# A change to a kernel

A Trainium2 kernel in raw Bass. Each change is traced through the code before it is run; then its result is given, and at the end why.

## The inputs

From the reference program:

~~~python
D_MODEL = 1024
BATCH = 1
SEQ = 128
DEPTH = 1
DEC_BATCH = 1
DEC_SEQ = 1024
PAST_LEN = 128
GRID_W = 64
D_MIX = D_MODEL
D_HY = D_MIX // 2
D_ML = D_MIX - D_HY
ML_HEADS = 4
ML_HD = D_ML // ML_HEADS
CHUNK = 128
HY_BANDS = 16
HY_EMB = 2 * HY_BANDS + 1
HY_FFN = 64
HY_DECAY_TARGET = 1e-2
HY_FAST_DECAY_PCT = 0.3
HY_SLOW_DECAY_PCT = 1.5
HY_MIN_DECAY = math.log(HY_DECAY_TARGET) / HY_SLOW_DECAY_PCT
HY_MAX_DECAY = math.log(HY_DECAY_TARGET) / HY_FAST_DECAY_PCT
D_FF = 2816
N_GATES = 4 * ML_HEADS
N_IN = 3 * D_HY + 4 * D_ML + N_GATES
N_MOD = 6 * D_MODEL
EPS = 1e-6
F32 = jnp.float32
kernel_name = 'hyena_mlstm_prefix_diffusion_step'
~~~

The reference program's inputs, by name, type and shape:

~~~text
x_prompt: float32 [1, 128, 1024]
x_sample: float32 [1, 1024, 1024]
state_mlstm_C: float32 [1, 1, 2, 4, 128, 128]
state_mlstm_n: float32 [1, 1, 2, 4, 128]
state_mlstm_m: float32 [1, 1, 2, 4]
c: float32 [1, 1024]
c_ctx: float32 [1024]
ada_w: float32 [1, 1024, 6144]
ada_b: float32 [1, 6144]
norm_mix_w: float32 [1, 1024]
w_in: float32 [1, 1024, 3600]
b_gate: float32 [1, 16]
hy_conv_w: float32 [1, 3, 1536]
hy_conv_b: float32 [1, 1536]
hy_filt_w1: float32 [1, 33, 64]
hy_filt_b1: float32 [1, 64]
hy_filt_w2: float32 [1, 64, 64]
hy_filt_b2: float32 [1, 64]
hy_filt_w3: float32 [1, 64, 64]
hy_filt_b3: float32 [1, 64]
hy_filt_w4: float32 [1, 64, 1024]
hy_freq: float32 [1, 64]
hy_bias: float32 [1, 512]
ml_conv_w: float32 [1, 3, 1024]
ml_conv_b: float32 [1, 1024]
ml_norm_w: float32 [1, 512]
w_out: float32 [1, 1024, 1024]
norm_ffn_w: float32 [1, 1024]
ffn_w_up: float32 [1, 1024, 5632]
ffn_conv_w: float32 [1, 3, 3, 5632]
ffn_conv_b: float32 [1, 5632]
ffn_w_down: float32 [1, 2816, 1024]
final_norm_w: float32 [1024]
~~~

## The kernel

This version passes the check below. Parts that the changes do not touch are left out, as marked.

~~~python
import math
from contextlib import ExitStack
import numpy as np
import concourse.bass as bass
from concourse import mybir
F32 = mybir.dt.float32
F32R = mybir.dt.float32r
ALU = mybir.AluOpType
ACT = mybir.ActivationFunctionType
P = 128
D = 1024
KD = D // P
LS, LP = 1024, 128
T = LS + LP
NB, BW = 3, 384
assert NB * BW == T
DH = 512
CH = DH // P
HEADS, HD = 4, 128
# ... lines 20 to 24 left out
UNIT = 2048
NT = T // P
ROWS = 64
PK = HEADS * NT
# ... lines 29 to 56 left out
def constants():
# ... lines 58 to 70 left out
    for kt in range(2):
        rows = slice(P * kt, P * kt + P)
        for a in range(2):
            for r in range(4):
                for b in range(2):
                    fwd_units[kt, :, a, r, b, :] = turn[a][r][rows, P * b:P * b + P].T
                inv_units[r % 2, :, r // 2, a, kt, :] = turn[a][r][rows] * (2.0 / 2048)
    fwd_units = fwd_units.reshape(2, P, UNIT)
    inv_units = inv_units.reshape(2, P, UNIT)
# ... lines 80 to 82 left out
    ident = np.eye(P)
# ... lines 84 to 86 left out
    return {n: np.ascontiguousarray(a, dtype=np.float32) for n, a in dict(
        k_z=zT, k_decay=decay, k_fwd=fwd_units, k_inv=inv_units, k_prompt=prompt,
        k_ident=ident, k_mask=mask).items()}
class Chain:
    def __init__(self, eng, sem):
        self.eng, self.sem, self.n = eng, sem, 0
# ... lines 93 to 96 left out
class WeightRing:
    def __init__(self, nc, ph, mem, used_at, ahead=0, first=0):
        self.nc, self.mem, self.ahead, self.first = nc, mem, ahead, first
# ... lines 100 to 105 left out
    def raw(self, u):
        return self.mem["w_raw"][:, self.slot(u), :]
# ... lines 108 to 111 left out
    def load(self, sp, u, src, view=None):
# ... lines 113 to 116 left out
    def split_hi(self, act, u, n=UNIT):
# ... lines 118 to 120 left out
        self.nc.scalar.activation(self.hi(u)[:, 0:n], self.raw(u)[:, 0:n], ACT.Copy).then_inc(self.hi_done, 1)
    def split_lo(self, pool, u, n=UNIT):
# ... lines 123 to 131 left out
def load_forward(sp, ring, io, u, at=0):
    if u == 0:
        ring.load(sp, at, io["k_prompt"], lambda r: r[:, 0:4 * P])
    else:
        ring.load(sp, at + u, io["k_fwd"][u - 1])
def forward_width(u):
    return 4 * P if u == 0 else UNIT
def load_w_out(sp, ring, io, u, at=0):
# ... lines 140 to 175 left out
    def sem(self, name):
        self.sems.append(self.sem_ctx.enter_context(self.nc.semaphore(f"{self.name}_{name}")))
        return self.sems[-1]
# ... lines 179 to 181 left out
class RowNorm:
    def __init__(self, nc, io, ph):
        self.nc, self.io = nc, io
# ... lines 185 to 204 left out
    def mean(self, dve, g):
        s = slice(3 * g, 3 * g + 3)
        dve.wait_ge(self.summed, 3 * g + 3)
        self.nc.vector.tensor_scalar(self.mean_sq[:, s], self.sum_sq[:, s], 1.0 / D, EPS, ALU.mult, ALU.add).then_inc(self.means, 1)
    def take_root(self, act, g):
        s = slice(3 * g, 3 * g + 3)
        act.wait_ge(self.means, g + 1)
        self.nc.scalar.activation(self.root[:, s], self.mean_sq[:, s], ACT.Sqrt).then_inc(self.roots, 1)
    def scale(self, dve, g):
        s = slice(3 * g, 3 * g + 3)
# ... lines 215 to 222 left out
PROMPT = slice(LS + GAP, WT)
# ... lines 224 to 231 left out
def project_and_hyena(nc, io, mem, dram, x, h_hi, h_lo, stage, first_memory):
# ... lines 233 to 236 left out
    with Phase(nc, "hyf") as mid:
# ... lines 238 to 242 left out
        c_hi = mid.sb("c_hi", [P, UNIT // 2], F32R)
        c_lo = mid.sb("c_lo", [P, UNIT // 2], F32R)
    with Phase(nc, "hyi") as late:
        i_hi = late.sb("i_hi", [P, 2, UNIT], F32R)
        i_lo = late.sb("i_lo", [P, 2, UNIT], F32R)
# ... lines 248 to 257 left out
    with Phase(nc, "proj") as ph:
        ps, par = mem["psum"], mem["par"]
# ... lines 260 to 278 left out
        silued = ph.sem("silu_done")
        scaled = ph.sem("key_scaled")
        stored = [ph.sem(f"stored{i}") for i in range(ST)]
# ... lines 282 to 288 stand in the diff
        sums_done = ph.sem("sums_done")
        odd = ph.sem("odd_copied")
# ... lines 291 to 327 left out
        ends, after, starts = chunks[:, 0:2, :], chunks[:, 2, :], chunks[:, 3, :]
        start, end, wc, m0 = (small[:, i:i + 1] for i in range(4))
        DIRS = (slice(0, PK), slice(64, 64 + PK))
        ROWS_OF = (slice(0, HEADS), slice(32, 32 + HEADS))
# ... lines 332 to 347 left out
        def kind(n):
            what, b, u = items[n]
            if what != "block":
                return what
# ... lines 352 to 380 left out
        def raw(u):
            return mem["w_raw"][:, 0, :]
# ... lines 383 to 406 left out
        for r in range(8):
            parts[12 + 2 * (r // 2), 2 * (r % 2)] = ("sums", r)
# ... lines 409 to 413 left out
        def part_at(n, i):
            return parts.get((n, i), (None, 0))
        def hv_stage(c):
            return stage_of(hv_items[c])
        def constant_raw(h):
            if h == 0:
                return mem["w_raw"][:, 1, 0:4 * P]
# ... lines 421 to 428 stand in the diff
        def by_two(a):
            return a[:].rearrange("p a c -> p (a c)").rearrange("p (t c) -> p t c", c=DH)
        blk = ph.block()
        @blk.sync
        def _(sp):
# ... lines 434 to 438 left out
            def store(n):
                what, b, u = items[n]
# ... lines 441 to 460 left out
            def load_spectrum(kt):
                if kt < 0:
                    sp.wait_ge(gated, CH)
                    sp.dma_start(by_two(ks)[:, 0:2], dram["kt_prompt"]).then_inc(k_in, 16)
                else:
                    sp.wait_ge(folded, kt + 1)
                    sp.dma_start(ks[:], dram["kt"][kt]).then_inc(k_in, 16)
            def store_spectrum(kt):
                sp.wait_ge(folded, kt + 2)
                if kt < 0:
                    sp.dma_start(dram["yp"], by_two(vs)[:, 0:2]).then_inc(spectrum_out, 16)
                else:
                    sp.dma_start(dram["ys"][kt], tiles(kt)[0][:]).then_inc(spectrum_out, 16)
            def load_inverse(e):
                if e:
                    sp.wait_ge(i_lo_done, e)
                else:
                    sp.wait_ge(c_lo_done, 9)
                if e == 0:
                    sp.dma_start(mem["w_raw"][:, 1, 0:2 * P], io["k_prompt"][:, 2 * P:4 * P]).then_inc(i_in, 16)
                else:
                    sp.dma_start(mem["w_raw"][:, 1, :], io["k_inv"][e - 1]).then_inc(i_in, 16)
            def load_y(g):
# ... lines 484 to 492 left out
                for kt in range(2):
                    src = dram["ys"][2 * kt + c // 2]
                    sp.dma_start(dst[:, kt], src[:, 4 * p:4 * p + 4, (c % 2) * P:(c % 2 + 1) * P]).then_inc(y_in, 16)
# ... lines 496 to 510 left out
            def gate_transfers(n):
# ... lines 512 to 545 left out
                if n == 31:
                    sp.wait_ge(gate_exp, 4)
                    for i, src in enumerate((g_top, g_inter)):
                        for d in range(2):
# ... lines 550 to 557 stand in the diff
                        c0 = units[u + 2]
# ... lines 559 to 578 stand in the diff
                if n in (21, 22):
                    load_inverse(n - 20)
                if 21 <= n <= 28:
# ... lines 582 to 586 left out
                if n == 30:
                    weights_ready(sp, 13)
                    sp.wait_ge(i_lo_done, 3)
                    for i in range(2):
                        sp.dma_start(cols(mem["w_raw"][:, i, :], 256), io["w_out"][0, :, 256 * i:256 * i + 256]
                                     .rearrange("(k p) c -> p k c", p=P)).then_inc(w_out_in, 16)
# ... lines 593 to 598 stand in the diff
            total = count(len(items) - 1, *STORED)
            for i in range(ST):
                sp.wait_ge(stored[i], 32 * ((total - i + ST - 1) // ST))
        @blk.gpsimd
        def _(pool):
# ... lines 604 to 617 left out
            def split_constants_lo(h):
                pool.wait_ge(c_hi_done, h + 1)
                n = constant_width(h)
                nc.gpsimd.tensor_tensor(c_lo[:, 0:n], constant_raw(h), c_hi[:, 0:n].bitcast(F32), ALU.subtract).then_inc(c_lo_done, 1)
            def constants_between(n, i):
                what, r = part_at(n, i)
                if what == "prompt":
                    split_constants_lo(1)
                if what == "sums" and r < 7:
                    split_constants_lo(r + 2)
            for n in range(len(items)):
# ... lines 629 to 636 left out
                if kind(n) == "k":
                    pool.wait_ge(silued, count(n, "q", "k"))
                    nc.gpsimd.tensor_scalar(stage_of(n), stage_of(n), HD ** -0.5, 0.0, ALU.mult, ALU.add).then_inc(scaled, 1)
# ... lines 640 to 643 left out
            nc.gpsimd.tensor_tensor(mem["w_lo"][:, 1, :], mem["w_raw"][:, 1, :], mem["w_hi"][:, 1, :].bitcast(F32), ALU.subtract)
        @blk.tensor
        def _(pe):
            def norm_chunk(n):
# ... lines 648 to 650 left out
                for i, t in enumerate(GROUPS[g]):
                    last = nc.tensor.transpose(ps[:, 6 + n % 2, i * P:(i + 1) * P], x[:, t, k * P:(k + 1) * P], mem["ident"][:])
# ... lines 653 to 676 left out
            def turn(c):
# ... lines 678 to 680 left out
                for j in range(8):
                    s0 = j // 2 + 512 * (j % 2)
                    last = nc.tensor.transpose(ps[:, 6 + j // 4, (j % 4) * P:(j % 4 + 1) * P], hv_stage(c)[:, s0:s0 + 509:4],
                                               mem["ident"][:])
                last.then_inc(v_turned, 1)
            def turn_prompt(c):
                pe.wait_ge(v_lo_done, 2 * c + 1)
                nc.tensor.transpose(ps[:, 6, 0:P], hv_stage(c)[:, PROMPT], mem["ident"][:]).then_inc(v_turned, 1)
            def sums(h):
                pe.wait_ge(c_lo_done, h + 1)
# ... lines 691 to 701 left out
                sine, half = (h - 1) % 2, (h - 1) // 2 % 2
                on = slice(half * (DH // 2), (half + 1) * (DH // 2))
# ... lines 704 to 710 left out
            def transform_back(g):
# ... lines 712 to 726 left out
                else:
# ... lines 728 to 730 left out
                    pairs = [(a, kt) for a in range(2) for kt in range(2)]
# ... lines 732 to 736 left out
            def convolution(n, i):
                what, j = part_at(n, i)
                if what == "turn":
                    turn(j)
                elif what == "turn_prompt":
                    turn_prompt(j)
                elif what == "prompt":
                    sums(0)
                elif what == "sums":
                    sums(j + 1)
                elif what == "back":
                    transform_back(j)
            for n in range(2, len(items)):
                what, b, u = items[n]
                wait_slot(pe, n)
                if what == "gates":
# ... lines 753 to 756 left out
                if what == "block":
# ... lines 758 to 776 left out
        def _(act):
            def split_unit_hi(u):
                if u >= 2:
                    act.wait_ge(loaded, 16 * (u - 1))
                nc.scalar.activation(mem["w_hi"][:, split_at(u), :], raw(u), ACT.Copy).then_inc(w_hi_done, 1)
            for n in range(CHUNKS):
                g, k = n // KD, n % KD
                act.wait_ge(full_done, n + 1)
                nc.scalar.activation(columns(h_hi[:, k, :], g), chunk(n), ACT.Copy).then_inc(hi_done, 1)
                if n == 13:
                    split_unit_hi(1)
            act.wait_ge(gw_in, 16 * 8)
# ... lines 789 to 795 stand in the diff
                nc.scalar.activation(c_hi[:, 0:n], constant_raw(h), ACT.Copy).then_inc(c_hi_done, 1)
            def split_inverse_hi(e):
# ... lines 798 to 804 left out
                nc.scalar.activation(i_hi[:, slot, 0:n], mem["w_raw"][:, 1, 0:n], ACT.Copy).then_inc(i_hi_done, 1)
            def split_y_hi(g):
# ... lines 807 to 809 left out
                nc.scalar.activation(y_hi[:], y_raw[:], ACT.Copy).then_inc(y_hi_done, 1)
            def convolution(n, i):
                what, j = part_at(n, i)
                if what in ("turn", "turn_prompt"):
                    step = 2 * j + (what == "turn_prompt")
                    act.wait_ge(v_turned, step + 1)
                    cut = slice(j * P, (j + 1) * P)
                    if what == "turn":
                        src = ps[:, 6:8, :].rearrange("p b (t c) -> p (b t) c", c=P)
                        nc.scalar.activation(v_hi[:, 0:8, cut], src, ACT.Copy).then_inc(v_hi_done, 1)
                    else:
                        nc.scalar.activation(v_hi[:, 8, cut], ps[:, 6, 0:P], ACT.Copy).then_inc(v_hi_done, 1)
                        if j == CH - 1:
                            split_constants_hi(0)
                elif what == "prompt":
                    split_constants_hi(1)
                elif what == "sums":
# ... lines 827 to 831 left out
                    nc.scalar.activation(by_two(tiles(j // 2)[0])[:, 2 * (j % 2) + 1, :], ps[:, 7, :], ACT.Copy).then_inc(odd, 1)
                elif what == "back":
                    act.wait_ge(back, j + 1)
                    if j == 0:
                        nc.scalar.activation(conv_p[:], ps[:, 6, :], ACT.Copy).then_inc(kept, 1)
                    elif j <= CH:
                        nc.scalar.activation(even[:, j - 1, :], ps[:, 6 + j % 2, :], ACT.Copy).then_inc(kept, 1)
# ... lines 839 to 865 left out
            for n in range(len(items)):
# ... lines 867 to 882 left out
                elif k == "tokens":
                    wait_stage_free(act, n)
                    slot = ps[:, 3 * (n % 2):3 * (n % 2) + 3, 0:256]
                    nc.scalar.activation(stage_of(n)[:, 0:768].rearrange("p (t c) -> p t c", c=256), slot,
                                         ACT.Copy if units[u] < OOFF else ACT.Sigmoid).then_inc(evac, 1)
# ... lines 888 to 899 left out
                if n == len(items) - 2:
                    act.wait_ge(w_out_in, 32)
                    nc.scalar.activation(mem["w_hi"][:, 1, :], mem["w_raw"][:, 1, :], ACT.Copy).then_inc(w_out_hi, 1)
        @blk.vector
        def _(dve):
# ... lines 905 to 938 left out
            def combine_sums(r):
                sums = by_two(tiles(r // 2)[0])
                top, low = sums[:, 2 * (r % 2), :], sums[:, 2 * (r % 2) + 1, :]
# ... lines 942 to 948 stand in the diff
                dve.wait_ge(spectrum_out, 16 * (at_ + 1))
                butterflies(step, tt, x[:], t[:])
                dve.wait_ge(k_in, 16 * (at_ + 2))
                ka, kb, va, vb = ks[:, 0:4], ks[:, 4:8], x[:, 0:4], x[:, 4:8]
                step.do(tt(t[:, 0:4], vb, kb, ALU.mult))
# ... lines 954 to 959 stand in the diff
                step.do(tt(x[:, 0:4], first, second, ALU.add))
                step.do(tt(x[:, 4:8], first, second, ALU.subtract))
                a, b = x[:, 0:3:2], x[:, 1:8:6]
                step.do(tt(t[:, 0:3:2], a, b, ALU.add))
                step.do(tt(t[:, 1:4:2], a, b, ALU.subtract))
                a, b = x[:, 4:7:2], x[:, 3:6:2]
                step.do(tt(t[:, 4:8:3], a, b, ALU.add))
                step.do(tt(t[:, 5:7], a, b, ALU.subtract))
                dve.sem_inc(folded, 1)
            def split_inverse_lo(e):
                dve.wait_ge(i_hi_done, e + 1)
                slot, n = INVERSE[e]
                tt(i_lo[:, slot, 0:n], mem["w_raw"][:, 1, 0:n], i_hi[:, slot, 0:n].bitcast(F32), ALU.subtract).then_inc(i_lo_done, 1)
# ... lines 973 to 990 left out
            def convolution(n, i):
                what, j = part_at(n, i)
                if what in ("turn", "turn_prompt"):
                    dve.wait_ge(v_hi_done, 2 * j + 1 + (what == "turn_prompt"))
                    cut = slice(j * P, (j + 1) * P)
                    if what == "turn":
# ... lines 997 to 1000 left out
                elif what == "prompt":
                    prompt_products()
# ... lines 1003 to 1009 stand in the diff
                    if j > CH:
                        finish(j - 1 - CH)
# ... lines 1012 to 1020 left out
            def gate_parts(n):
# ... lines 1022 to 1042 left out
                if n == 27:
# ... lines 1044 to 1046 left out
                    for d, on in enumerate(ROWS_OF):
                        sample, prompt = slice(0, NT - 1), slice(NT - 1, NT)
                        first, rest, before = (0, slice(1, 8), slice(0, 7)) if d == 0 else (7, slice(0, 7), slice(1, 8))
# ... lines 1050 to 1065 left out
                if n == 31:
                    dve.wait_ge(gate_exp, 4)
                    nc.vector.tensor_scalar_mul(g_diag, mem["ident"][:], wc[:, 0:1]).then_inc(gate_diag, 1)
            for n in range(len(items)):
# ... lines 1070 to 1080 left out
                turning = part_at(n, 2)[0] == "turn"
# ... lines 1082 to 1085 left out
                stt(out=out, in0=src[:, 0:WT], scalar=w[0], in1=out, op0=ALU.mult, op1=ALU.add).then_inc(tap_done, 1)
                dve.wait_ge(tap_done, c)
                stt(out=out, in0=src[:, 2:WT + 2], scalar=w[2], in1=out, op0=ALU.mult, op1=ALU.add).then_inc(conved, 1)
# ... lines 1089 to 1094 stand in the diff
ROUND = 12582912.0
FW = DH + LP
def modulation_and_taps(nc, io, mem, k_hi, k_lo):
# ... lines 1098 to 1101 left out
    with Phase(nc, "filt") as ph:
        rows = ph.sb("rows", [P, 6, P])
        cond = ph.sb("cond", [P, KD, 2])
        ada = ph.sb("ada", [P, RING, UNIT])
# ... lines 1106 to 1156 left out
        ps, par = mem["psum"], mem["par"]
# ... lines 1158 to 1173 left out
        n_rows = len(small) + 5
# ... lines 1175 to 1177 left out
        part_at = [range(sum(sizes[:i]), sum(sizes[:i + 1])) for i in range(len(sizes))]
        assert sum(sizes) == PARTS
        def positions_of(j):
            if j == NT - 1:
                return 0, slice(DH, FW)
            r, half = j // 2, j % 2
            return half, slice(r, r + 509, 4)
        def forward_raw(u):
            return mem["w_raw"][:, u % 2, 0:forward_width(u)]
        blk = ph.block()
        @blk.sync
        def _(sp):
            sp.dma_start(mem["ident"][:], io["k_ident"]).then_inc(ident_in, 16)
            sp.dma_start(h[:], io["k_z"]).then_inc(mlp_in, 16)
            sp.wait_ge(wide_zero, 1)
            for src, i, n in layer_w:
                for half in range(2):
                    at_ = 64 * half
# ... lines 1196 to 1201 left out
            for p in range(PARTS):
                if p >= RING:
                    sp.wait_ge(part_done, p - RING + 1)
                r0, c0 = P * (p % KD), UNIT * (p // KD)
                sp.dma_start(ada[:, p % RING, :], io["ada_w"][0, r0:r0 + P, c0:c0 + UNIT]).then_inc(ada_in[p % RING], 16)
                if p == 0:
                    for half in range(2):
                        sp.dma_start(w4[64 * half:64 * half + 64, :], io["hy_filt_w4"][0]).then_inc(w4_in, 16)
# ... lines 1210 to 1213 left out
            sp.dma_start(forward_raw(0), io["k_prompt"]).then_inc(forward_in[0], 16)
            sp.dma_start(forward_raw(1), io["k_fwd"][0]).then_inc(forward_in[1], 16)
# ... lines 1216 to 1236 left out
        def _(pe):
# ... lines 1238 to 1243 left out
            def turn_rows(i):
                bank, at_ = row_place[i]
                nc.tensor.transpose(ps[:, bank, at_ * P:(at_ + 1) * P], rows[:, i, :], mem["ident"][:]).then_inc(par_t, 1)
            def turn_group(g):
# ... lines 1248 to 1252 left out
                for b in range(4):
                    last = nc.tensor.transpose(ps[:, mod_bank(g), b * P:(b + 1) * P], part_rows[:, g % 2, b * P:(b + 1) * P],
                                               mem["ident"][:])
                last.then_inc(mod_turned, 1)
            def ada_parts(group):
                for p in part_at[group]:
# ... lines 1259 to 1274 left out
            for layer in range(1, 3):
                mlp_layer(layer)
                if layer == 2:
                    pe.wait_ge(rows_in, 16 * n_rows)
# ... lines 1279 to 1284 left out
            for j in range(NT):
                if j >= 2:
                    pe.wait_ge(tapped, 2 * (j - 1))
                half, at_ = positions_of(j)
                on = slice(64 * half, 64 * half + 64)
# ... lines 1290 to 1304 left out
        def _(act):
# ... lines 1306 to 1316 left out
            def copy_group(g):
# ... lines 1318 to 1321 left out
                for side in range(SIDES):
                    on = slice(32 * side, 32 * side + 2)
                    nc.scalar.activation(part_rows[on, g % 2, :], ps[on, ADA_BANK + g % 2, :], ACT.Copy).then_inc(group_copied, 1)
            for layer in range(3):
# ... lines 1326 to 1329 left out
                if layer == 1:
                    act.wait_ge(w4_done, 2)
                    nc.scalar.activation(w4_hi, w4_pm[:], ACT.Copy).then_inc(w4_split, 1)
            act.wait_ge(sin_done, 6)
            nc.scalar.activation(h_hi[:], h[:], ACT.Copy).then_inc(h_split, 1)
            for j in range(NT):
# ... lines 1336 to 1339 left out
                nc.scalar.activation(k_hi[:, :, j, :], summed[:, j % 2], ACT.Copy).then_inc(k_hi_done, 1)
# ... lines 1341 to 1346 left out
            for u in range(2):
                act.wait_ge(forward_in[u], 16)
                n = forward_width(u)
                nc.scalar.activation(mem["w_hi"][:, u, 0:n], forward_raw(u), ACT.Copy).then_inc(forward_hi, 1)
# ... lines 1351 to 1435 left out
def filter_spectra(nc, io, mem, dram, x_hi, x_lo, norm, stage):
    STEPS4 = [(kt, half) for kt in range(2) for half in range(2)]
    HC2 = DH // 2
    with Phase(nc, "kt") as ph:
# ... lines 1440 to 1453 left out
        ps = mem["psum"]
# ... lines 1455 to 1460 left out
        def _(sp):
# ... lines 1462 to 1468 left out
            for n in range(4):
                sp.wait_ge(spec_done, n + 1)
                sp.dma_start(dram["kt"][n], spec[:, n % 2]).then_inc(spec_out[n % 2], 16)
# ... lines 1472 to 1481 left out
        def _(pe):
# ... lines 1483 to 1490 left out
            for g in range(12):
                kt, half = STEPS4[g // 3]
                ring.ready(pe, kt + 1)
                wh, wl = halves(kt + 1)
# ... lines 1495 to 1498 left out
                on = slice(HC2 * half, HC2 * half + HC2)
# ... lines 1500 to 1510 left out
        def _(act):
            ring.split_hi(act, 2)
            for g in range(12):
# ... lines 1514 to 1519 left out
                nc.scalar.activation(low_part(g).rearrange("p a c -> p (a c)"), pair(g)[:, 1, :], ACT.Copy).then_inc(odd, 1)
# ... lines 1521 to 1560 left out
def phase_mlstm(nc, io, mem, dram):
    HC = HEADS
    with Phase(nc, "mlstm") as outer:
        q = outer.sb("q", [P, HC, T])
        hacc = outer.sb("h", [P, NT, HC, HD])
        C = outer.sb("C", [P, 2, 8, HD + 1])
        sum_sq = outer.sb("sum_sq", [P, NT, HC])
        chunk_scan(nc, io, mem, dram, q, hacc, C, sum_sq)
        mlstm_output(nc, io, mem, dram, hacc, C, q, sum_sq)
def chunk_scan(nc, io, mem, dram, q, hacc, C, sum_sq):
    ps = mem["psum"]
# ... lines 1572 to 1575 left out
    E = HD + 1
    RB = 3
    order = []
    for un in units:
        if un[1] not in order:
            order.append(un[1])
    first_unit = {c: min(n for n, un in enumerate(units) if un[1] == c) for c in order}
    second_unit = {c: max(n for n, un in enumerate(units) if un[1] == c) for c in order}
# ... lines 1584 to 1591 left out
    with Phase(nc, "scan") as ph:
# ... lines 1593 to 1596 left out
        kn = ph.sb("k_tok", [P, NT, HC, HD])
        v = ph.sb("v", [P, NT, HC, HD + 1])
        c_rows = ph.sb("c_rows", [P, 8, HD])
        n_rows = ph.sb("n_rows", [8, HD])
# ... lines 1601 to 1607 left out
        square = ph.sb("square", [P, HC, HD])
# ... lines 1609 to 1611 left out
        c_in = ph.sem("state_in")
# ... lines 1613 to 1618 left out
        c_turned = ph.sem("state_transposed")
        c_copied = ph.sem("state_copied")
# ... lines 1621 to 1634 left out
        B_S, B_N, B_C = 0, 2, 6
        blk = ph.block()
        def heads(bank):
            return ps[:, bank, :].rearrange("p (h d) -> p h d", h=HC)
# ... lines 1639 to 1647 left out
        def keys_before(n):
            return sum(1 for c in order if first_unit[c] <= n)
        @blk.sync
        def _(sp):
            def load_chunk(c):
                tok = slice(c * P, (c + 1) * P)
                sp.dma_start(k[:, :, tok], dram["k"][:, :, tok].rearrange("h p t -> p h t")).then_inc(chunk_in[c], 16)
                sp.dma_start(q[:, :, tok], dram["q"][:, :, tok].rearrange("h p t -> p h t")).then_inc(chunk_in[c], 16)
                sp.dma_start(v[:, c, :, 0:HD], dram["v"][c].rearrange("p (h d) -> p h d", h=HEADS)).then_inc(chunk_in[c], 16)
            def load_rows(n):
                d, c, s, up = units[n]
                if n >= RB:
                    sp.wait_ge(top_done, n - RB + 1)
                    sp.wait_ge(qw_done, n - RB + 1)
# ... lines 1662 to 1678 stand in the diff
            def scores(n):
                d, c, s, up = units[n]
                tok = slice(c * P, (c + 1) * P)
# ... lines 1682 to 1686 left out
                for h in range(HC):
                    ins = nc.tensor.matmul(heads(B_S + n % 2)[:, h, :], k[:, h, tok], q[:, h, tok], start=True, stop=True)
                ins.then_inc(score, 1)
            def turn_keys(c, bank):
                pe.wait_ge(chunk_in[c], 48)
                for h in range(HC):
                    ins = nc.tensor.transpose(heads(bank)[:, h, :], k[:, h, c * P:(c + 1) * P], mem["ident"][:])
                ins.then_inc(k_turned, 1)
            for i, src in enumerate((0, 1, 2)):
# ... lines 1696 to 1707 stand in the diff
                if n + 1 < N:
                    scores(n + 1)
                pe.wait_ge(prob_done, n + 1)
                if n + 1 < N and n >= 1 and is_first(n + 1):
                    turn_keys(units[n + 1][1], B_S + n % 2)
                if n == 0:
# ... lines 1714 to 1721 stand in the diff
                if updates_upto_same(n):
                    pe.wait_ge(state_done, updates_upto_same(n))
                for h in range(HC):
# ... lines 1725 to 1730 stand in the diff
                    pe.wait_ge(k_copied, keys_before(n))
                    if j >= 1:
                        pe.wait_ge(state_done, j)
                    for h in range(HC):
                        ins = nc.tensor.matmul(wide(B_C, h), kn[:, c, h, :], wv[:, j % 2, h, :], start=True, stop=True)
                    ins.then_inc(state_mm, 1)
        @blk.gpsimd
        def _(pool):
# ... lines 1739 to 1745 left out
            nc.gpsimd.memset(v[:, :, :, HD:HD + 1], 1.0).then_inc(ones_set, 1)
            nc.gpsimd.memset(C[:, 0], 0.0).then_inc(cleared, 1)
# ... lines 1748 to 1769 left out
        def _(act):
            def copy_keys(i):
                act.wait_ge(k_turned, i + 1)
                c = order[i]
                bank = 1 if i == 0 else B_S + (first_unit[c] - 1) % 2
                nc.scalar.activation(kn[:, c], heads(bank), ACT.Copy).then_inc(k_copied, 1)
# ... lines 1776 to 1793 left out
            def set_h(n):
                act.wait_ge(den_done, n + 1)
                num = B_N + 2 * (n % 2)
                for h in range(HC):
                    ins = nc.scalar.activation(hacc[:, units[n][1], h, :], wide(num, h)[:, 0:HD], ACT.Copy,
                                               scale=den[:, n % 2, h:h + 1])
                ins.then_inc(set_done, 1)
            act.wait_ge(col_done, 1)
            decays(0)
            copy_keys(0)
# ... lines 1804 to 1810 stand in the diff
                    copy_keys(order.index(units[n + 1][1]))
                if n + 2 < N:
                    decays(n + 2)
# ... lines 1814 to 1819 left out
        def _(dve):
            step = Chain(dve, step_sem)
            tt, stt = nc.vector.tensor_tensor, nc.vector.scalar_tensor_tensor
            def probabilities(n):
# ... lines 1824 to 1827 left out
                tt(prob[:, n % 2], heads(B_S + n % 2), dec[:, n % 2], ALU.mult).then_inc(prob_done, 1)
            dve.wait_ge(col_turned, 1)
            step.do(nc.vector.tensor_copy(col[:].rearrange("p a b -> p (a b)"), ps[:, 2, 0:3 * P]))
            nc.vector.tensor_copy(wcb[:], ps[:, 2, 3 * P:4 * P]).then_inc(col_done, 1)
# ... lines 1832 to 1839 stand in the diff
                    probabilities(n + 1)
                if up:
                    j, r0 = updates_before(n), 4 * d
                    dve.wait_ge(state_mm, j + 1)
                    for h in range(HC):
                        r = 64 * d + NT * h + c
                        ins = stt(out=C[:, s, r0 + h, :], in0=C[:, s, r0 + h, :], scalar=wcb[:, r:r + 1],
                                  in1=wide(B_C, h), op0=ALU.mult, op1=ALU.add)
# ... lines 1848 to 1851 left out
                sums = ps[:, num:num + 2, 0:2 * E].rearrange("p b (h e) -> p b h e", h=2)[:, :, :, HD]
                dn = den[:, n % 2]
                step.do(nc.vector.tensor_copy(dn.rearrange("p (b h) -> p b h", b=2), sums))
# ... lines 1855 to 1861 left out
                for h in range(HC):
                    ins = stt(out=hacc[:, c, h, :], in0=wide(num, h)[:, 0:HD], scalar=dn[:, h:h + 1], in1=hacc[:, c, h, :],
# ... lines 1864 to 1866 left out
def mlstm_output(nc, io, mem, dram, hacc, C, stage, ss):
    ps = mem["psum"]
    HC = HEADS
    with Phase(nc, "mout") as ph:
        o = ph.sb("o", [P, NT, HC, HD])
        c_out = ph.sb("c_out", [P, 8, HD])
        n_out = ph.sb("n_out", [8, HD])
# ... lines 1874 to 1886 left out
        def _(sp):
# ... lines 1888 to 1893 left out
            for t in range(0, NT, 3):
                sp.wait_ge(cp, t + 3)
                at_ = slice(t * P, (t + 3) * P)
# ... lines 1897 to 1899 left out
        def _(pool):
            pool.wait_ge(w_out_hi, 1)
            nc.gpsimd.tensor_tensor(mem["w_lo"][:, 0, :], mem["w_raw"][:, 0, :], mem["w_hi"][:, 0, :].bitcast(F32), ALU.subtract)
        @blk.tensor
        def _(pe):
            for i in range(2):
                for h in range(HC):
                    ins = nc.tensor.transpose(ps[:, 4 + i, h * P:(h + 1) * P], C[:, 0, 4 * i + h, 0:HD], mem["ident"][:])
            nc.tensor.transpose(ps[0:8, 6, 0:P], C[:, 0, :, HD], mem["ident"][:]).then_inc(c_tr, 1)
            for t in range(NT):
# ... lines 1910 to 1912 left out
                for h in range(HC):
                    ins = nc.tensor.transpose(ps[:, t % 4, h * P:(h + 1) * P], hacc[:, t, h, :], mem["ident"][:])
                ins.then_inc(tr, 1)
        @blk.scalar
        def _(act):
            act.wait_ge(c_tr, 1)
            for i in range(2):
                nc.scalar.activation(c_out[:, 4 * i:4 * i + 4, :].rearrange("p h d -> p (h d)"), ps[:, 4 + i, :], ACT.Copy)\
                  .then_inc(c_cp, 1)
            nc.scalar.activation(n_out[:], ps[0:8, 6, 0:P], ACT.Copy).then_inc(c_cp, 1)
            nc.scalar.activation(mem["w_hi"][:, 0, :], mem["w_raw"][:, 0, :], ACT.Copy).then_inc(w_out_hi, 1)
# ... lines 1924 to 1926 left out
            for t in range(NT):
                act.wait_ge(tr, t + 1)
                for h in range(HC):
                    ins = nc.scalar.activation(stage[:, h, t * P:(t + 1) * P], ps[:, t % 4, h * P:(h + 1) * P], ACT.Copy,
# ... lines 1931 to 1933 left out
        def _(dve):
            step = Chain(dve, step_sem)
            tt = nc.vector.tensor_tensor
            nc.vector.tensor_scalar(ss[:], ss[:], 1.0 / HD, EPS, ALU.mult, ALU.add).then_inc(mean, 1)
            dve.wait_ge(root, 1)
            step.do(nc.vector.reciprocal(ss[:], ss[:]))
            for t in range(NT):
                step.do(tt(hacc[:, t], hacc[:, t], ss[:, t, :].unsqueeze(2).broadcast_to([P, HC, HD]), ALU.mult))
# ... lines 1942 to 1969 left out
def ffn_norm(nc, mem, x, mean_sq, h_hi, h_lo):
    AFFINE_ON_DVE, LO_ON_DVE = (1, 5, 7), (2, 6)
    ps = mem["psum"]
    with Phase(nc, "norm2") as ph:
# ... lines 1974 to 2018 left out
        def _(act):
            nc.scalar.activation(root[:], mean_sq[:], ACT.Sqrt).then_inc(root_done, 1)
            for k in range(KD):
# ... lines 2022 to 2025 left out
                nc.scalar.activation(h_hi[:, k, :], full[:, k % 3, :], ACT.Copy).then_inc(hi_done, 1)
# ... lines 2027 to 2032 left out
        def _(dve):
# ... lines 2034 to 2036 left out
            for t in range(NT):
                nc.vector.tensor_scalar_mul(diag[:, t, :], mem["ident"][:], rstd[:, t:t + 1]).then_inc(diag_done, 1)
# ... lines 2039 to 2050 left out
def output_projection(nc, io, mem, dram, x, mean_sq):
    ps = mem["psum"]
    with Phase(nc, "oproj") as ph:
# ... lines 2054 to 2068 left out
        sums = ph.sem("token_sums")
# ... lines 2070 to 2087 left out
        def _(act):
            for k in range(KD):
                act.wait_ge(y_in[k % 4], 16 * (k // 4 + 1))
                nc.scalar.activation(y_hi[:, k, :], y[:, k % 4, :], ACT.Copy).then_inc(hi, 1)
            for n in range(2 * NT):
                t, half = n // 2, n % 2
                act.wait_ge(x_turned, n + 1)
                nc.scalar.activation(x[:, 4 * half:4 * half + 4, t * P:(t + 1) * P],
                                     ps[:, 6 + half, :].rearrange("p (k t) -> p k t", t=P), ACT.Copy).then_inc(x_done, 1)
# ... lines 2097 to 2118 left out
        def _(dve):
# ... lines 2120 to 2126 left out
            dve.wait_ge(sums, 1)
            nc.vector.tensor_scalar(mean_sq[:], ps[:, 6, 0:NT], 1.0 / D, EPS, ALU.mult, ALU.add)
        @blk.tensor
        def _(pe):
# ... lines 2131 to 2165 left out
            last.then_inc(sums, 1)
def feed_forward(nc, io, mem, x, h_hi, h_lo):
    ps, par = mem["psum"], mem["par"]
# ... lines 2169 to 2175 left out
    with Phase(nc, "mlp") as ph:
# ... lines 2177 to 2194 left out
        w_raw, w_hi, w_lo = mem["w_raw"][:, 0, :], mem["w_hi"], mem["w_lo"]
# ... lines 2196 to 2206 left out
        def unit(kind, i, half=0):
            return units.index((kind, i, half))
        def release(u):
            kind, i, half = units[u]
# ... lines 2211 to 2215 left out
        def load(sp, u):
            kind, i, half = units[u]
# ... lines 2218 to 2230 left out
        def split_hi(act, u):
# ... lines 2232 to 2236 left out
            nc.scalar.activation(w_hi[:, u % 2, :], w_raw, ACT.Copy).then_inc(w_hi_done, 1)
        def split_lo(pool, u):
# ... lines 2239 to 2241 left out
            nc.gpsimd.tensor_tensor(w_lo[:, u % 2, :], w_raw, w_hi[:, u % 2, :].bitcast(F32), ALU.subtract).then_inc(w_lo_done, 1)
# ... lines 2243 to 2282 left out
        def _(act):
# ... lines 2284 to 2299 left out
            def gated_hi(i, j):
# ... lines 2301 to 2305 left out
                nc.scalar.activation(gated_pair(i, j)[0], acc_a[:, j, :], ACT.Copy).then_inc(g_hi_done, 1)
# ... lines 2307 to 2438 left out
    ps = mem["psum"]
# ... lines 2440 to 2507 left out
def build(nc, io):
    with ExitStack() as ctx:
        def sb(name, shape, dt=F32):
            return ctx.enter_context(nc.sbuf_tensor(name, shape, dt))
        mem = {"psum": ctx.enter_context(nc.psum_tensor("psum", [P, 8, 512], F32)),
               "par": sb("par", [P, NPAR]), "mod": sb("mod", [P, 48, 2]),
               "gain_mix": sb("gain_mix", [P, KD, 2]), "gain_ffn": sb("gain_ffn", [P, KD, 2]),
               "ident": sb("ident", [P, P]), "ones": sb("ones", [P, P]),
               "filter_gain": sb("filter_gain", [P, 2 * CH]),
               "w_raw": sb("w_raw", [P, 2, UNIT]), "w_hi": sb("w_hi", [P, 2, UNIT], F32R),
               "w_lo": sb("w_lo", [P, 2, UNIT], F32R)}
        dram = {n: nc.dram_tensor(f"scratch_{n}", shape, F32).ap() for n, shape in dict(
            x0=(CH, P, T), hv=(CH, P, T), q=(CH, P, T), k=(CH, P, T),
            v=(NT, P, DH), o=(NT, P, DH), y=(KD, P, T), scan_rows=(2, 2 * HEADS, T),
            kt=(4, P, 8, DH // 2), kt_prompt=(P, 2, DH), ys=(4, P, 8, DH // 2), yp=(P, 2, DH), gate_rows=(2, 2, HEADS, T), chunk_ends=(2, 2, PK), chunk_starts=(2, PK)).items()}
# ... lines 2523 to 2550 left out
    io = {n: nc.dram_tensor(n, a.shape, F32, kind="ExternalInput").ap() for n, a in arrays.items()}
    for n, shape in OUTS:
        io[n] = nc.dram_tensor(n, shape, F32, kind="ExternalOutput").ap()
# ... lines 2554 to 2556 left out
~~~

## The check

Each version is built for the chip and then run in the instruction-level simulator with its race detector on. The run must end, and the outputs must be finite and agree with the reference within bounds. A version can fail by a data race, a semaphore race, a deadlock, NaN or inf, wrong values, a read of memory that it has not written, or a refusal by the build. The simulator fills memory that was never written with NaN and refuses most reads of bytes that still belong to an earlier tile.

## Change 1, to the kernel above

~~~diff
--- before.py
+++ after.py
@@ -282,7 +282,7 @@
         v_turned = ph.sem("v_transposed")
         v_hi_done = ph.sem("v_hi_done")
         v_lo_done = ph.sem("v_lo_done")
-        c_in = ph.sem("constants_in")
+        c_in = [ph.sem(f"{what}_in") for what in ("prompt_constants", "cosines", "sines")]
         c_hi_done = ph.sem("constants_hi")
         c_lo_done = ph.sem("constants_lo")
         k_in = ph.sem("k_spectrum_in")
@@ -421,8 +421,10 @@
             return mem["w_raw"][:, 1, UNIT // 2 * ((h - 1) % 2):UNIT // 2 * ((h - 1) % 2) + UNIT // 2]
         def constant_width(h):
             return 4 * P if h == 0 else UNIT // 2
+        def constant_kind(h):
+            return 0 if h == 0 else 1 + (h - 1) % 2
         def constant_loads(h):
-            return 1 if h == 0 else 2 + (h - 1) // 4
+            return 1 if h == 0 else 1 + (h - 1) // 4
         INVERSE = ((1, 2 * P), (0, UNIT), (1, UNIT))
         def tiles(at_):
             return (cross, vs) if at_ % 2 == 0 else (vs, cross)
@@ -550,8 +552,14 @@
                             sp.dma_start(packed(dram["scan_rows"][i, HEADS * d:HEADS * d + HEADS, :]), src[DIRS[d], :]).then_inc(rows_out, 16)
                     for d in range(2):
                         sp.dma_start(io["new_m"][0, 0, d].rearrange("(h o) -> h o", o=1), after[ROWS_OF[d], NT - 1:NT]).then_inc(rows_out, 16)
+            def load_constants(h):
+                sp.wait_ge(c_lo_done, max(1, h - 1))
+                half = slice(UNIT // 2 * ((h - 1) % 2), UNIT // 2 * ((h - 1) % 2) + UNIT // 2)
+                sp.dma_start(constant_raw(h), io["k_fwd"][(h - 1) // 4][:, half]).then_inc(c_in[constant_kind(h)], 16)
             for n in range(len(items)):
                 u = items[n][2]
+                if n in (13, 15):
+                    load_constants(5 if n == 13 else 6)
                 if n == first_item(u):
                     if u + 2 < len(units):
                         weights_ready(sp, u + 1)
@@ -559,20 +567,16 @@
                         sp.dma_start(cols(raw(u + 2), 256), io["w_in"][0, :, c0:c0 + 256].rearrange("(k p) c -> p k c", p=P))\
                           .then_inc(loaded, 16)
                 if n == 4:
-                    sp.dma_start(constant_raw(0), io["k_prompt"]).then_inc(c_in, 16)
+                    sp.dma_start(constant_raw(0), io["k_prompt"]).then_inc(c_in[0], 16)
                 if n == 9:
                     load_spectrum(-1)
                 if n == 10:
-                    sp.wait_ge(c_lo_done, 1)
-                    sp.dma_start(mem["w_raw"][:, 1, :], io["k_fwd"][0]).then_inc(c_in, 16)
-                if n == 15:
-                    sp.wait_ge(c_lo_done, 5)
-                    sp.dma_start(mem["w_raw"][:, 1, :], io["k_fwd"][1]).then_inc(c_in, 16)
-                if n in (11, 13, 15, 17, 19):
-                    kt = (n - 13) // 2
-                    store_spectrum(kt)
-                    if kt < 3:
-                        load_spectrum(kt + 1)
+                    load_constants(1)
+                    load_constants(2)
+                if n in (11, 19):
+                    store_spectrum((n - 13) // 2)
+                if n == 11:
+                    load_spectrum(0)
                 if n == 19:
                     load_inverse(0)
                     load_y(0)
@@ -593,6 +597,10 @@
                 gate_transfers(n)
                 if kind(n) in STORED:
                     store(n)
+                if n in (13, 15, 17):
+                    kt = (n - 13) // 2
+                    store_spectrum(kt)
+                    load_spectrum(kt + 1)
             sp.wait_ge(rows_out, 16 * 6)
             sp.wait_ge(w_out_in, 32)
             sp.wait_ge(y_out, 16 * CH)
@@ -789,7 +797,7 @@
             nc.scalar.activation(gh[:], gw[:], ACT.Copy).then_inc(gw_hi, 1)
             act.wait_ge(turned, CHUNKS)
             def split_constants_hi(h):
-                act.wait_ge(c_in, 16 * constant_loads(h))
+                act.wait_ge(c_in[constant_kind(h)], 16 * constant_loads(h))
                 if h:
                     act.wait_ge(sums_done, h)
                 n = constant_width(h)
@@ -942,7 +950,7 @@
                 dve.wait_ge(odd, r + 1)
                 step.do(tt(top, ps[:, 6, :], low, ALU.add))
                 tt(low, ps[:, 6, :], low, ALU.subtract).then_inc(read, 1)
-            def fold(r):
+            def fold_products(r):
                 at_ = r // 2
                 t, x = tiles(at_)
                 dve.wait_ge(read, r + 2)
@@ -954,6 +962,9 @@
                 step.do(tt(t[:, 4:8], va, kb, ALU.mult))
                 step.do(tt(va, va, ka, ALU.mult))
                 step.do(tt(vb, vb, ka, ALU.mult))
+            def fold_sums(r):
+                t, x = tiles(r // 2)
+                va, vb = x[:, 0:4], x[:, 4:8]
                 step.do(tt(t[:, 0:4], va, t[:, 0:4], ALU.subtract))
                 step.do(tt(t[:, 4:8], vb, t[:, 4:8], ALU.add))
                 first, second = t[:, 0:8:2], t[:, 1:8:2]
@@ -1003,7 +1014,9 @@
                 elif what == "sums":
                     combine_sums(j)
                     if j % 2:
-                        fold(j)
+                        fold_products(j)
+                    if j == 7:
+                        fold_sums(j)
                 elif what == "back":
                     if 1 <= j < 2 * CH:
                         split_y_lo(j + 1)
@@ -1089,6 +1102,9 @@
                 if k == "hv":
                     dve.wait_ge(conved, c)
                     tt(out, out, x1[:, items[n][1] - 2 * CH, :], ALU.mult).then_inc(gated, 1)
+                what, j = part_at(n - 1, 2)
+                if what == "sums" and j < 7:
+                    fold_sums(j)
                 if not turning:
                     convolution(n, 2)
 TWO_PI_PARTS = (6.28125, 0.0019350051879882812, 3.019916050561733e-07)
@@ -1662,17 +1678,18 @@
                 for i in range(2):
                     src = dram["scan_rows"][i:i + 1, HC * d:HC * d + HC, c * P:(c + 1) * P]
                     sp.dma_start(spread[:, n % RB, i], src.broadcast_to([P, HC, P])).then_inc(rows_in[n % RB], 16)
-            load_chunk(order[0])
             sp.dma_start(mask[:], io["k_mask"]).then_inc(mask_in, 16)
             load_rows(0)
+            load_chunk(order[0])
             load_rows(1)
             sp.dma_start(c_rows[:], io["state_mlstm_C"][0, 0].rearrange("d h e k -> e (d h) k")).then_inc(c_in, 16)
             sp.dma_start(n_rows[:], io["state_mlstm_n"][0, 0].rearrange("d h k -> (d h) k")).then_inc(c_in, 16)
             load_chunk(order[1])
             load_rows(2)
-            for c in order[2:]:
-                load_chunk(c)
+            load_chunk(order[2])
             for n in range(3, N):
+                if n < len(order):
+                    load_chunk(order[n])
                 load_rows(n)
         @blk.tensor
         def _(pe):
@@ -1696,12 +1713,13 @@
                 nc.tensor.transpose(ps[:, 2, i * P:(i + 1) * P], mem["gates"][:, src * P:(src + 1) * P], mem["ident"][:])
             nc.tensor.matmul(ps[:, 2, 3 * P:4 * P], mem["ones"][:], mem["gates"][:, 3 * P:4 * P], start=True, stop=True)\
               .then_inc(col_turned, 1)
+            def turn_state():
+                pe.wait_ge(c_in, 32)
+                for i in range(8):
+                    nc.tensor.transpose(ps[:, B_C + i // 4, (i % 4) * P:(i % 4 + 1) * P], c_rows[:, i, :], mem["ident"][:])
+                nc.tensor.transpose(ps[:, 5, 0:8], n_rows[:], mem["ident"][0:8, 0:8]).then_inc(c_turned, 1)
             scores(0)
             turn_keys(order[0], 1)
-            pe.wait_ge(c_in, 32)
-            for i in range(8):
-                nc.tensor.transpose(ps[:, 3 + i // 4, (i % 4) * P:(i % 4 + 1) * P], c_rows[:, i, :], mem["ident"][:])
-            nc.tensor.transpose(ps[:, 5, 0:8], n_rows[:], mem["ident"][0:8, 0:8]).then_inc(c_turned, 1)
             for n in range(N):
                 d, c, s, up = units[n]
                 num = B_N + 2 * (n % 2)
@@ -1714,8 +1732,6 @@
                     pe.wait_ge(col_done, 1)
                     pe.wait_ge(ones_set, 1)
                     pe.wait_ge(cleared, 1)
-                if n < 2:
-                    pe.wait_ge(c_copied, 3)
                 if n >= 2:
                     wait_out(pe, n - 2)
                 pe.wait_ge(qw_done, n + 1)
@@ -1725,6 +1741,9 @@
                     nc.tensor.matmul(wide(num, h), prob[:, n % 2, h, :], v[:, c, h, :], start=True, stop=False)
                     ins = nc.tensor.matmul(wide(num, h), qw[:, n % 2, h, :], C[:, s, 4 * d + h, :], start=False, stop=True)
                 ins.then_inc(num_done, 1)
+                if n == 0:
+                    turn_state()
+                    pe.wait_ge(c_copied, 3)
                 if up:
                     j = updates_before(n)
                     pe.wait_ge(wv_done, j + 1)
@@ -1804,7 +1823,7 @@
             decays(1)
             act.wait_ge(c_turned, 1)
             for i in range(2):
-                nc.scalar.activation(C[:, 1, 4 * i:4 * i + 4, 0:HD], heads(3 + i), ACT.Copy).then_inc(c_copied, 1)
+                nc.scalar.activation(C[:, 1, 4 * i:4 * i + 4, 0:HD], heads(B_C + i), ACT.Copy).then_inc(c_copied, 1)
             nc.scalar.activation(C[:, 1, :, HD], ps[:, 5, 0:8], ACT.Copy).then_inc(c_copied, 1)
             for n in range(N):
                 if n + 1 < N and n >= 1 and is_first(n + 1):
@@ -1832,8 +1851,9 @@
             dve.wait_ge(col_done, 1)
             probabilities(0)
             dve.wait_ge(cleared, 1)
-            dve.wait_ge(c_copied, 3)
             for n in range(N):
+                if n == 2:
+                    dve.wait_ge(c_copied, 3)
                 d, c, s, up = units[n]
                 num = B_N + 2 * (n % 2)
                 if n + 1 < N:
~~~

### Trace

1. The hunks in order.
 - (a) `c_in` becomes three semaphores: prompt, cosines, sines.
 - (b) `constant_kind` is new and `constant_loads` changes.
 - (c) `load_constants(h)` loads one 1024-column half of `w_raw[:, 1]`; constants 5 and 6 are loaded at the top of sync items 13 and 15.
 - (d) Constants 1 and 2 are loaded at item 10; the two whole-slot loads are removed.
 - (e) Spectrum store and load for items 13, 15, 17 move behind `store(n)`.
 - (f) ScalarE waits on `c_in[kind]`.
 - (g) `fold` splits into `fold_products` and `fold_sums`; `fold_sums` runs one item later, or at once for j = 7.
 - (h) Scan loads are reordered.
 - (i) The state transposes move behind unit 0's numerators and from banks 3, 4 to 6, 7; bank 5 stays.
 - (j) The `c_copied` waits move on TensorE and VectorE.

2. Constant halves. `constant_raw(h)` gives half 0 for odd h and half 1 for even h. Kinds are 1 for odd h and 2 for even h. Loads are 1 for h = 1..4 and 2 for h = 5..8. The loads issued are h = 1, 2, 5, 6, so each of `c_in[1]` and `c_in[2]` reaches 32. The source `(h - 1) // 4` is 0, 0, 1, 1 and the half is 1024 wide, equal to `constant_width`. Constants 3, 4, 7 and 8 re-split resident halves.

3. Can a load overwrite a half still being read? Load 5 overwrites half 0, whose last readers are the two splits of h = 3. The low split of h = 3 is the fourth `c_lo_done` increment, and the wait is `max(1, h - 1)` = 4. Load 6 overwrites half 1, last read for h = 4, increment five, and waits for 5. `split_constants_lo` itself waits `c_hi_done, h + 1`, so ScalarE's read is covered too. Loads 1 and 2 wait for 1, the prompt split. No byte is overwritten early.

4. Can the second DMA on `c_in[1]` fill the first wait of 16? The Trainium skill's DMA page warns that two transfers in flight on one semaphore can do so. Load 5 is issued only after the h = 3 split, which follows the h = 1 wait on 16 in ScalarE order. The same holds for load 6 after h = 4 and h = 2. The two halves loaded together at item 10 have separate semaphores. That separation is what keeps the counts exact.

5. Blocking at sync item 13. `c_lo_done` 4 needs the h = 3 split, which pool does at "sums" r = 1, part (12, 2). ScalarE's split waits `sums_done` 3, that is `sums(2)` on TensorE in the same part. None of this shows a need for a transfer issued at item 13 or later; weights run two units ahead. At item 15 the wait is 5, from h = 4 at part (14, 0). h = 5 is split at (14, 2) and h = 6 at (16, 0), after their loads in sync order.

6. Fold split, data. r = 1: `tiles(0)` is (cross, vs). The products leave results in t and in va, vb of x; `fold_sums` rebuilds the same views and defines `first, second` itself. All steps use the same `step` chain. The next VectorE combine, r = 2 at part (14, 0), writes `tiles(1)[0]` = vs, after `fold_sums(1)` in item 13. For kt = 1, 2, 3 `ks` is overwritten only after `folded, kt + 1`, raised at the end of `fold_sums`.

7. ScalarE also writes vs: the "odd" copy for j = 2 goes to `by_two(tiles(1)[0])`, while `fold_sums(1)` reads vs later than before. What orders it? The waits before that copy are left out. The earlier fold also ran on VectorE and read vs after `read` was raised, so `read` alone could not have ordered this copy. The printed lines do not show which wait does it; a wait on `folded` would still cover the new place. This stays as residual doubt.

8. Fold split, coverage and waits. `part_at(n - 1, 2)` is "sums" with j = 1, 3, 5 at n = 13, 15, 17; j = 7 folds at item 18 and is excluded by `j < 7`. At n = 0 the key (-1, 2) gives None. Whether items 13, 15 and 17 reach the loop tail depends on omitted lines 1070-1080. Sync at the end of 13 waits `folded` 2, raised in VectorE item 13. `fold_products(3)` at (14, 2) waits `spectrum_out` 32 and `k_in` 48, both issued at the end of sync item 13. `store(13)` now comes first and concerns the same item's output, so no printed cycle appears. Item 19's store of spectrum 3 waits for 5, raised in item 18.

9. Scan loads. `order[0..2]` are loaded explicitly, then `order[3..8]` inside the range from 3, one before each `load_rows(n)`, so all nine chunks are loaded. Keys are turned only for `n >= 1 and is_first(n + 1)`, apart from `order[0]`; hence unit 1 shares unit 0's chunk, and unit n needs at most about `order[n - 1]`. `load_rows(n)` waits only on counts n - 2. Chunks therefore arrive ahead of use.

10. Does unit 0 read `C[:, 1]` before it is written? Units 0 and 1 share a chunk. Two scan directions starting on one chunk fits the single prompt chunk. `mlstm_output` emits `C[:, 0]` and the matching `new_m` takes prompt chunk `NT - 1`, so the prompt uses s = 0, which pool clears and TensorE waits for with `cleared`. The `units` list is omitted, but these lines agree. Unit 1 onward follows `pe.wait_ge(c_copied, 3)`.

11. Banks. Unit 0 numerators use banks 2, 3; the transposes use 6, 7 and 5. Unit 1 numerators (4, 5) and the first state product (6, 7) both come after `c_copied` 3 on TensorE. VectorE reads bank 6 or 7 only after `state_mm`, later still, and bank 5 only after unit 1's product. ScalarE reads `heads(B_C + i)`, matching. No collision of the sort the skill's PSUM page describes arises.

12. Cycle at unit 0? ScalarE stops at `c_turned` after `decays(0)`, `copy_keys(0)`, `decays(1)`. TensorE needs `prob_done` 1, `qw_done` 1, `col_done`, `ones_set`, `cleared`. `probabilities(0)` precedes VectorE's loop, and ScalarE's inputs for unit 0 are already issued. The producer of `qw` is not printed, but unit 0's decays precede the stop. VectorE's update at n = 0 follows `state_mm` 1, itself after the state copy; its wait at n = 2 precedes the sample states.

13. No printed line yields a fault. The riskiest new access is unit 0 running before the state copy, closed by its use of the cleared `C[:, 0]` and the `c_copied` wait right after. Next is the late read of vs against ScalarE's odd copy, whose guard is unprinted. The forecast is a pass.

Verdict before the run: it passes the check (chance of passing: 82 in 100).

### Result

The version passed the check. It also gave the right result on a Trainium2 chip.

## Why change 1 passed

A near version failed with a semaphore race:

~~~text
SemaphoreRace: Activation (I-4891) waits for semaphore $192 proj_constants_in >= 32, which can be met by SP (I-1415) (incremented it to 32) and also by SP (I-1417) (incremented it to 48): on hardware the wait may pass after either.
~~~

From that version to this one:

~~~diff
--- before.py
+++ after.py
@@ -283,5 +283,5 @@
         v_hi_done = ph.sem("v_hi_done")
         v_lo_done = ph.sem("v_lo_done")
-        c_in = ph.sem("constants_in")
+        c_in = [ph.sem(f"{what}_in") for what in ("prompt_constants", "cosines", "sines")]
         c_hi_done = ph.sem("constants_hi")
         c_lo_done = ph.sem("constants_lo")
@@ -422,6 +422,8 @@
         def constant_width(h):
             return 4 * P if h == 0 else UNIT // 2
+        def constant_kind(h):
+            return 0 if h == 0 else 1 + (h - 1) % 2
         def constant_loads(h):
-            return 1 if h == 0 else 2 + 2 * ((h - 1) // 4) + (h - 1) % 2
+            return 1 if h == 0 else 1 + (h - 1) // 4
         INVERSE = ((1, 2 * P), (0, UNIT), (1, UNIT))
         def tiles(at_):
@@ -554,5 +556,5 @@
                 sp.wait_ge(c_lo_done, max(1, h - 1))
                 half = slice(UNIT // 2 * ((h - 1) % 2), UNIT // 2 * ((h - 1) % 2) + UNIT // 2)
-                sp.dma_start(constant_raw(h), io["k_fwd"][(h - 1) // 4][:, half]).then_inc(c_in, 16)
+                sp.dma_start(constant_raw(h), io["k_fwd"][(h - 1) // 4][:, half]).then_inc(c_in[constant_kind(h)], 16)
             for n in range(len(items)):
                 u = items[n][2]
@@ -566,5 +568,5 @@
                           .then_inc(loaded, 16)
                 if n == 4:
-                    sp.dma_start(constant_raw(0), io["k_prompt"]).then_inc(c_in, 16)
+                    sp.dma_start(constant_raw(0), io["k_prompt"]).then_inc(c_in[0], 16)
                 if n == 9:
                     load_spectrum(-1)
@@ -796,5 +798,5 @@
             act.wait_ge(turned, CHUNKS)
             def split_constants_hi(h):
-                act.wait_ge(c_in, 16 * constant_loads(h))
+                act.wait_ge(c_in[constant_kind(h)], 16 * constant_loads(h))
                 if h:
                     act.wait_ge(sums_done, h)
~~~

The easiest place to break was the constants refill. At item 10, `load_constants(1)` and `load_constants(2)` are issued back to back: each waits only `c_lo_done` 1, so both transfers are in flight together.

In the near version both raised one `c_in`. The prompt load took it to 16, then the two halves to 32 and 48. `constant_loads(1)` was 2, so ScalarE waited for 32. The message says that wait "can be met by SP (I-1415)" and also by "SP (I-1417)", likely these two loads. The skill's DMA page gives the chip rule: two transfers in flight on one semaphore can fill each other's count, so it advises one semaphore per in-flight slot.

Here `.then_inc(c_in[constant_kind(h)], 16)` puts cosines and sines on separate semaphores. Each carries two loads, h = 1 and 5, or 2 and 6. Load 5 waits `c_lo_done` 4 and load 6 waits 5. The matching low splits wait `c_hi_done`, and ScalarE passed the earlier wait of 16 before raising it. The counts 16 and 32 therefore each have one meaning. The same `c_lo_done` waits keep a refill from overwriting a half that a split still reads.

The trace in hindsight. The forecast was right. Step 4 decided it: it asked whether two transfers could fill one count and closed it with separate semaphores and the `c_lo_done` order, the place where the near version failed. Step 7's doubt, the ScalarE odd copy into vs against the later `fold_sums(1)`, rested on left-out lines; the pass shows no race there, but not which line guards it. Step 8 leaned on omitted loop lines, and steps 9, 10 and 12 on the omitted `units` list and `qw` producer. The simulator pass supports their conclusions, and the chip run gave the right result.

To carry over. When one load is split into two that are in flight together, check that each has its own semaphore or that every wait on a shared one counts both, and that a later load on the same semaphore is issued only after the earlier wait has passed or after the increments it counts have arrived.
